# A change to a kernel

A Trainium2 kernel in Tile. Each change is traced through the code before it is run; then its result is given, and at the end why.

## The inputs

From the reference program:

~~~python
D_MODEL = 1024
BATCH = 1
SEQ = 256
DEPTH = 2
H_A = 8
D_A = 64
H_I = 4
D_I = 64
TOPK_MAX = 256
H_B = 4
D_B = 64
D_FF = 2816
CONV_W = 3
PLE_DIM = 256
ROPE_THETA = 10000.0
Q_BLOCK = 128
EPS = 1e-6
W_A = H_A * D_A
W_B = H_B * 2 * D_B
N_IN = W_A + D_A + D_A + H_I * D_I + D_I + H_I + 2 * (H_B * 2 * D_B) + W_B + 2 * D_MODEL
kernel_name = 'hybrid_dsa_diffattn_convffn_ple'
_drawn_inputs = setup_inputs
def setup_inputs(seed: int = 0) -> dict:
    key = jax.random.key(seed)
    ks = jax.random.split(key, 24)
    f32 = jnp.float32
    def nrm(k, shape, scale):
        return jax.random.normal(k, shape, f32) * scale
    def gain(k, shape):
        return 1.0 + 0.05 * jax.random.normal(k, shape, f32)
    return {
        'x': nrm(ks[0], (BATCH, SEQ, D_MODEL), 1.0),
        'p': nrm(ks[1], (DEPTH, BATCH, SEQ, PLE_DIM), 1.0),
        'g_mix_norm': gain(ks[2], (DEPTH, D_MODEL)),
        'w_in': nrm(ks[3], (DEPTH, D_MODEL, N_IN), D_MODEL ** -0.5),
        'g_qa': gain(ks[4], (DEPTH, D_A)),
        'g_ka': gain(ks[5], (DEPTH, D_A)),
        'g_qb': gain(ks[6], (DEPTH, D_B)),
        'g_kb': gain(ks[7], (DEPTH, D_B)),
        'lam_q1': nrm(ks[8], (DEPTH, D_B), 0.1),
        'lam_k1': nrm(ks[9], (DEPTH, D_B), 0.1),
        'lam_q2': nrm(ks[10], (DEPTH, D_B), 0.1),
        'lam_k2': nrm(ks[11], (DEPTH, D_B), 0.1),
        'g_subln': gain(ks[12], (DEPTH, 2 * D_B)),
        'w_branch_a': nrm(ks[13], (DEPTH, W_A, D_MODEL), W_A ** -0.5),
        'w_branch_b': nrm(ks[14], (DEPTH, W_B, D_MODEL), W_B ** -0.5),
        'w_out': nrm(ks[15], (DEPTH, D_MODEL, D_MODEL), D_MODEL ** -0.5),
        'g_ffn_norm': gain(ks[16], (DEPTH, D_MODEL)),
        'w_up': nrm(ks[17], (DEPTH, D_MODEL, 2 * D_FF), D_MODEL ** -0.5),
        'conv_w': nrm(ks[18], (DEPTH, CONV_W, 2 * D_FF), CONV_W ** -0.5),
        'conv_b': nrm(ks[19], (DEPTH, 2 * D_FF), 0.02),
        'w_down': nrm(ks[20], (DEPTH, D_FF, D_MODEL), D_FF ** -0.5),
        'g_ple_norm': gain(ks[21], (DEPTH, D_MODEL)),
        'w_ple_gate': nrm(ks[22], (DEPTH, D_MODEL, D_MODEL), D_MODEL ** -0.5),
        'w_ple_proj': nrm(ks[23], (DEPTH, PLE_DIM, D_MODEL), PLE_DIM ** -0.5),
    }
def setup_inputs(seed=0):
    import zlib
    import numpy as np
    out = dict(_drawn_inputs(seed))
    spreads = {}
    factors = {'g_qa': 6.04,
     'g_ka': 5.461,
     'lam_q1': 3.551,
     'lam_k2': 3.165,
     'conv_b': 2.766,
     'g_ple_norm': 4.495}
    for name, (base, spread) in spreads.items():
        noise = np.random.default_rng([zlib.crc32(name.encode()), seed]).standard_normal(out[name].shape)
        drawn = base * np.exp(spread * noise) if base else spread * noise
        out[name] = __import__('jax').numpy.asarray(drawn.astype(out[name].dtype))
    for name, factor in factors.items():
        out[name] = (out[name] * factor).astype(out[name].dtype)
    return out
~~~

## The kernel

This version passes the check below.

~~~python
import math
from contextlib import ExitStack
import concourse.bass as bass
import concourse.tile as tile
from concourse import mybir
from concourse.masks import make_identity
from concourse._compat import with_exitstack
F32 = mybir.dt.float32
F32R = mybir.dt.float32r
AF = mybir.ActivationFunctionType
ALU = mybir.AluOpType
AX = mybir.AxisListType
PSUM = bass.MemoryType.PSUM
P = 128
L = 256
D = 1024
DEPTH = 2
DFF = 2816
NF = DFF // P
KD = D // P
TOPK = 64
EPS = 1e-6
NEG = -1.0e30
SENT = -3.0e38
SENT_T = -2.0e38
C_IDX, C_QA, C_QB, C_KB, C_VB, C_G, C_BR, C_OUT, C_UP, C_DN, C_PG, C_PP = (
    0, 2, 4, 6, 8, 10, 18, 22, 26, 48, 59, 63)
NCHUNK = 64
N_IDX = 452
PREFETCH = 3
@with_exitstack
def decoder_kernel(ctx: ExitStack, tc: tile.TileContext, x, pT, ws, fc, tb, rope, out):
    nc = tc.nc
    const = ctx.enter_context(tc.tile_pool(name="const", bufs=1))
    wpool = ctx.enter_context(tc.tile_pool(name="wpool", bufs=1))
    blk = ctx.enter_context(tc.tile_pool(name="blk", bufs=8))
    sm = ctx.enter_context(tc.tile_pool(name="sm", bufs=2))
    T2 = dict(tag="t2", bufs=10)
    F4 = dict(tag="f4", bufs=3)
    ps_acc = ctx.enter_context(tc.tile_pool(name="ps_acc", bufs=4, space=PSUM))
    ps_tp = ctx.enter_context(tc.tile_pool(name="ps_tp", bufs=4, space=PSUM))
    h = const.tile([P, 2, D], F32, name="h")
    for i in range(2):
        nc.sync.dma_start(h[:, i, :], x[i * P:(i + 1) * P, :])
    nload = [0]
    ready = {}
    def load(idx):
        l, c = divmod(idx, NCHUNK)
        raw = wpool.tile([P, 2048], F32, name="raw", bufs=2)
        nc.sync.dma_start(raw, ws[l, c])
        wh = wpool.tile([P, 2048], F32R, name="wh", bufs=4)
        wl = wpool.tile([P, 2048], F32R, name="wl", bufs=4)
        nc.scalar.activation(wh, raw, AF.Copy)
        nc.vector.tensor_sub(wl, raw, wh.bitcast(F32))
        ready[idx] = (wh, wl)
    def chunk(l, c):
        idx = l * NCHUNK + c
        while nload[0] < min(idx + PREFETCH, DEPTH * NCHUNK):
            load(nload[0])
            nload[0] += 1
        return ready.pop(idx)
    fcs = []
    for l in range(DEPTH):
        f = const.tile([P, 201], F32, name=f"fc{l}")
        nc.scalar.dma_start(f, fc[l])
        fcs.append(f)
    rp = const.tile([P, 2, 2, 64], F32, name="rp")
    nc.scalar.dma_start(rp, rope)
    ident = const.tile([P, P], F32, name="ident")
    make_identity(nc, ident)
    cm = const.tile([P, L], F32, name="cm")
    nc.gpsimd.memset(cm, 0.0)
    nc.gpsimd.affine_select(out=cm[:, P:], in_=cm[:, P:], compare_op=ALU.is_ge, fill=NEG, base=0,
                            pattern=[[-1, P]], channel_multiplier=1)
    mhalf = const.tile([P, 8], F32, name="mhalf")
    nc.gpsimd.memset(mhalf, -0.5)
    def rpow(dst, src, mul, add):
        n = src.shape[1]
        t = sm.tile([P, 8], F32, name="pw", bufs=4)
        nc.gpsimd.tensor_scalar(t[:, :n], src, mul, add, op0=ALU.mult, op1=ALU.add)
        nc.gpsimd.tensor_tensor(dst, t[:, :n], mhalf[:, :n], op=ALU.pow)
    def row_rstd():
        rs = sm.tile([P, 2], F32, name="rstd", bufs=2)
        for i in range(2):
            ss = sm.tile([P, 1], F32, name="ss", bufs=2)
            junk = sm.tile([P, D], F32, name="junk", **F4)
            nc.scalar.activation(junk, h[:, i, :], AF.Square, accum_out=ss)
            rpow(rs[:, i:i + 1], ss, 1.0 / D, EPS)
        return rs
    def split_T(srcs, nk, scale, hi, lo):
        for k0 in range(0, nk, 2):
            pt = ps_tp.tile([P, 2, L], F32, name="tp")
            for j in range(2):
                for i in range(2):
                    nc.tensor.transpose(pt[:, j, i * P:(i + 1) * P],
                                        srcs[i][:, (k0 + j) * P:(k0 + j + 1) * P], ident)
            s = scale(k0)
            if s is None or isinstance(s, float):
                s = 1.0 if s is None else s
                nc.scalar.activation(hi[:, k0:k0 + 2, :], pt, AF.Copy, scale=s)
                nc.vector.scalar_tensor_tensor(lo[:, k0:k0 + 2, :], pt, s, hi[:, k0:k0 + 2, :].bitcast(F32),
                                               op0=ALU.mult, op1=ALU.subtract)
            else:
                for j in range(2):
                    s = scale(k0 + j)
                    nc.scalar.activation(hi[:, k0 + j, :], pt[:, j, :], AF.Copy, scale=s)
                    nc.vector.scalar_tensor_tensor(lo[:, k0 + j, :], pt[:, j, :], s,
                                                   hi[:, k0 + j, :].bitcast(F32),
                                                   op0=ALU.mult, op1=ALU.subtract)
    def hl(name):
        return (blk.tile([P, 8, L], F32R, tag="blk", name=name + "h"),
                blk.tile([P, 8, L], F32R, tag="blk", name=name + "l"))
    def gemm_a(xh, xl, ks, weights, n, evict):
        acc = [ps_acc.tile([P, 512], F32, name="acc") for _ in range(2)]
        for q, k in enumerate(ks):
            wh, wl = weights(q)
            for i in range(2):
                a, b = xh[:, k, i * P:(i + 1) * P], xl[:, k, i * P:(i + 1) * P]
                o = acc[i][:, :n]
                nc.tensor.matmul(o, a, wh, start=q == 0, stop=False)
                nc.tensor.matmul(o, a, wl, start=False, stop=False)
                nc.tensor.matmul(o, b, wh, start=False, stop=q == len(ks) - 1)
        for i in range(2):
            evict(i, acc[i])
    def stream(l, c0, n=512, per=4):
        cur = {}
        def w(q):
            c, r = divmod(q, per)
            if c not in cur:
                cur.clear()
                cur[c] = chunk(l, c0 + c)
            wh, wl = cur[c]
            return wh[:, r * 512:r * 512 + n], wl[:, r * 512:r * 512 + n]
        return w
    for l in range(DEPTH):
        lam_init = 0.8 - 0.6 * math.exp(-0.3 * l)
        f = fcs[l]
        t = sm.tile([P, 512], F32, name="tbl", **T2)
        nc.scalar.dma_start(t, tb[l])
        g_mix, g_ffn, g_ple = f[:, 0:8], f[:, 8:16], f[:, 16:24]
        cw = f[:, 24:200].rearrange("p (f c) -> p f c", c=4)
        gsub = sm.tile([P, 1], F32, name="gsub")
        nc.vector.tensor_scalar(gsub, f[:, 200:201], 1.0 - lam_init, None, op0=ALU.mult)
        lm = sm.tile([P, 4], F32, name="lm")
        lj = sm.tile([P, 2, 64], F32, name="lj")
        lv = t[:, 256:512].rearrange("p (a b) -> p a b", b=64)
        nc.vector.tensor_mul(lj, lv[:, 0:2, :], lv[:, 2:4, :])
        nc.vector.reduce_sum(lm[:, 0:2], lj, axis=AX.X)
        nc.scalar.activation(lm[:, 2:4], lm[:, 0:2], AF.Exp)
        nlam = sm.tile([P, 1], F32, name="nlam")
        nc.vector.tensor_sub(nlam, lm[:, 3:4], lm[:, 2:3])
        nc.vector.tensor_scalar(nlam, nlam, -lam_init, None, op0=ALU.add)
        rt = {}
        for gi, nm in enumerate(("qa", "ka", "qb", "kb")):
            tabs = sm.tile([P, 2, 2, 64], F32, name=f"rt_{nm}", bufs=1)
            g = t[:, gi * 64:(gi + 1) * 64]
            for i in range(2):
                nc.vector.tensor_mul(tabs[:, i, 0, :], rp[:, i, 0, :], g)
                for a, b in ((0, 32), (32, 0)):
                    nc.vector.tensor_mul(tabs[:, i, 1, a:a + 32], rp[:, i, 1, a:a + 32], g[:, b:b + 32])
            rt[nm] = tabs
        rt["i"] = rp
        rs = row_rstd()
        uh, ul = hl("u")
        split_T([h[:, 0, :], h[:, 1, :]], KD, lambda k: g_mix[:, k:k + 1], uh, ul)
        rsh = sm.tile([P, 2], F32, name="rsh")
        nc.vector.tensor_scalar(rsh, rs, 0.5, None, op0=ALU.mult)
        def project(c0, n, name):
            pr = [sm.tile([P, 512], F32, name=f"pr{name}", **T2) for _ in range(2)]
            def ev(i, acc):
                nc.scalar.activation(pr[i][:, :n], acc[:, :n], AF.Copy, scale=rs[:, i:i + 1])
            gemm_a(uh, ul, range(KD), stream(l, c0, n), n, ev)
            return pr
        def rope_rows(dst, src, n, tabs, i, dup=False):
            m1 = sm.tile([P, 8, 64], F32, name="m1", **T2)[:, :n, :]
            m2 = sm.tile([P, 8, 64], F32, name="m2", **T2)[:, :n, :]
            tA = tabs[:, i, 0, :].unsqueeze(1)
            nc.vector.tensor_mul(m1, src, tA.broadcast_to([P, n, 64]))
            for a, b in ((0, 32), (32, 0)):
                tB = tabs[:, i, 1, a:a + 32].unsqueeze(1)
                nc.vector.tensor_mul(m2[:, :, a:a + 32], src[:, :, b:b + 32], tB.broadcast_to([P, n, 32]))
            if dup:
                nc.vector.tensor_add(dst, m1.broadcast_to([P, 2, 64]), m2.broadcast_to([P, 2, 64]))
            else:
                nc.vector.tensor_add(dst, m1, m2)
        def head_ss(src, n):
            sq = sm.tile([P, 8, 64], F32, name="sq", **T2)[:, :n, :]
            ss = sm.tile([P, 8], F32, name="hss", bufs=3)
            nc.scalar.activation(sq, src, AF.Square)
            nc.vector.reduce_sum(ss[:, :n], sq, axis=AX.X)
            return ss[:, :n]
        def transposed(srcs, nb, dst):
            for b0 in range(0, nb, 2):
                n = min(2, nb - b0)
                pt = ps_tp.tile([P, 2, L], F32, name="tp")
                for j in range(n):
                    for i in range(2):
                        nc.tensor.transpose(pt[:, j, i * P:(i + 1) * P],
                                            srcs[i][:, (b0 + j) * P:(b0 + j + 1) * P], ident)
                nc.scalar.activation(dst[:, b0:b0 + n, :], pt[:, :n, :], AF.Copy)
        pi = project(C_IDX, N_IDX, "i")
        kk = []
        iq = []
        for i in range(2):
            v = pi[i]
            kki = sm.tile([P, 4, 64], F32, name="kk")
            rope_rows(kki[:, 0:2, :], v[:, 0:64].unsqueeze(1), 1, rt["ka"], i, dup=True)
            rope_rows(kki[:, 2:4, :], v[:, 384:448].unsqueeze(1), 1, rt["i"], i, dup=True)
            rk = sm.tile([P, 1], F32, name="rk")
            rpow(rk, head_ss(v[:, 0:64].unsqueeze(1), 1), 1.0 / 64, EPS)
            nc.vector.tensor_scalar(kki[:, 0:2, :], kki[:, 0:2, :], rk, None, op0=ALU.mult)
            kk.append(kki.rearrange("p a b -> p (a b)"))
            iqi = sm.tile([P, 4, 64], F32, name="iq")
            rope_rows(iqi, v[:, 128:384].rearrange("p (a b) -> p a b", b=64), 4, rt["i"], i)
            iq.append(iqi.rearrange("p a b -> p (a b)"))
        kT = sm.tile([P, 2, L], F32, name="kT", bufs=1)
        transposed(kk, 2, kT)
        iqT = sm.tile([P, 2, L], F32, name="iqT", **T2)
        transposed(iq, 2, iqT)
        mask = []
        for i in range(2):
            S = P * (i + 1)
            cmi = cm[:, 256 - S:]
            rel = sm.tile([P, 4, L], F32, name="rel", **F4)[:, :, :S]
            for r in range(2):
                ps = ps_tp.tile([P, 2, L], F32, name="tp")
                for b in range(2):
                    nc.tensor.matmul(ps[:, b, :S], iqT[r * 64:(r + 1) * 64, b, i * P:(i + 1) * P],
                                     kT[r * 64:(r + 1) * 64, 1, :S], start=True, stop=True)
                nc.scalar.activation(rel[:, r:4:2, :], ps[:, :, :S], AF.Relu)
            wv = sm.tile([P, 4], F32, name="wv")
            nc.vector.tensor_scalar(wv, pi[i][:, 448:452], 0.0625, None, op0=ALU.mult)
            sc = sm.tile([P, L], F32, name="sc")[:, :S]
            nc.vector.scalar_tensor_tensor(sc, rel[:, 0, :], wv[:, 0:1], cmi, op0=ALU.mult, op1=ALU.add)
            for hh in range(1, 4):
                nc.vector.scalar_tensor_tensor(sc, rel[:, hh, :], wv[:, hh:hh + 1], sc,
                                               op0=ALU.mult, op1=ALU.add)
            m8 = sm.tile([P, 8], F32, name="m8")
            for _ in range(TOPK // 8):
                nc.vector.max(m8, sc)
                nc.vector.match_replace(sc, m8, sc, SENT)
            mk = sm.tile([P, L], F32, name=f"mk{i}", bufs=1)[:, :S]
            nc.vector.tensor_scalar(mk, sc, SENT_T, NEG, op0=ALU.is_gt, op1=ALU.mult)
            if i == 0:
                nc.vector.tensor_add(mk, mk, cmi)
            mask.append(mk)
        def maps(qT, kTf, i, mk, rq, post):
            S = P * (i + 1)
            mx = sm.tile([P, 2, 4], F32, name="mx")
            nb = sm.tile([P, 2, 4], F32, name="nb")
            sums = sm.tile([P, 2, 4], F32, name="sums")
            rqv = rq.rearrange("p (b r) -> p r b", r=2)
            pe = blk.tile([P, 8, L], F32, tag="blk", name="pe")[:, :, :S]
            for hq in range(2):
                lgs = []
                for r in range(2):
                    ps = ps_tp.tile([P, 2, L], F32, name="tp")
                    for m in range(2):
                        b = 2 * hq + m
                        nc.tensor.matmul(ps[:, m, :S], qT[r * 64:(r + 1) * 64, b, i * P:(i + 1) * P],
                                         kTf(r, b)[:, :S], start=True, stop=True)
                    lg = sm.tile([P, 2, L], F32, name="lg", **T2)[:, :, :S]
                    nc.vector.tensor_add(lg, ps[:, :, :S], mk.unsqueeze(1).broadcast_to([P, 2, S]))
                    nc.vector.reduce_max(mx[:, r, 2 * hq:2 * hq + 2], lg, axis=AX.X)
                    lgs.append(lg)
                hs = slice(2 * hq, 2 * hq + 2)
                nc.vector.scalar_tensor_tensor(nb[:, :, hs], mx[:, :, hs], -1.0, rqv[:, :, hs],
                                               op0=ALU.mult, op1=ALU.mult)
                for r in range(2):
                    for m in range(2):
                        b = 2 * hq + m
                        nc.scalar.activation(pe[:, 2 * b + r, :], lgs[r][:, m, :], AF.Exp,
                                             bias=nb[:, r, b:b + 1], scale=rqv[:, r, b:b + 1],
                                             accum_out=sums[:, r, b:b + 1])
            return pe, sums
        def ptrans(src, nh, i):
            nb = i + 1
            dst = blk.tile([P, 16, P], F32, tag="blk", name="pt")
            n = nh * nb
            for a in range(0, n, 4):
                pt = ps_tp.tile([P, 4, P], F32, name="tp")
                for j in range(min(4, n - a)):
                    hh, sb = divmod(a + j, nb)
                    nc.tensor.transpose(pt[:, j, :], src[:, hh, sb * P:(sb + 1) * P], ident)
                nc.scalar.activation(dst[:, a:a + 4, :], pt, AF.Copy)
            return dst
        pq = project(C_QA, 512, "q")
        qr, rq = [], []
        for i in range(2):
            v = pq[i].rearrange("p (a b) -> p a b", b=64)
            q = sm.tile([P, 512], F32, name="qr", **T2)
            rope_rows(q.rearrange("p (a b) -> p a b", b=64), v, 8, rt["qa"], i)
            r_ = sm.tile([P, 8], F32, name="rq", bufs=4)
            rpow(r_, head_ss(v, 8), 1.0, 64 * EPS)
            qr.append(q)
            rq.append(r_)
        qaT = sm.tile([P, 4, L], F32, name="qaT", **F4)
        transposed(qr, 4, qaT)
        ob2 = blk.tile([P, 2, D], F32, tag="blk", name="ob2")
        obf = [ob2[:, i, :] for i in range(2)]
        for i in range(2):
            pe, sums = maps(qaT, lambda r, b: kT[r * 64:(r + 1) * 64, 0, :], i, mask[i], rq[i], None)
            pt = ptrans(pe, 8, i)
            po = ps_tp.tile([P, 8, 64], F32, name="tp")
            for hh in range(8):
                for sb in range(i + 1):
                    nc.tensor.matmul(po[:, hh, :], pt[:, hh * (i + 1) + sb, :], pi[sb][:, 64:128],
                                     start=sb == 0, stop=sb == i)
            rcp = sm.tile([P, 2, 4], F32, name="rcp")
            nc.vector.reciprocal(rcp, sums)
            nc.vector.tensor_mul(obf[i][:, 0:512].rearrange("p (b r c) -> p b r c", r=2, c=64),
                                 po.rearrange("p (b r) c -> p b r c", r=2),
                                 rcp.rearrange("p r b -> p b r").unsqueeze(3).broadcast_to([P, 4, 2, 64]))
        pq = project(C_QB, 512, "q")
        qr, rq = [], []
        for i in range(2):
            v = pq[i].rearrange("p (a b) -> p a b", b=64)
            q = sm.tile([P, 512], F32, name="qr", **T2)
            rope_rows(q.rearrange("p (a b) -> p a b", b=64), v, 8, rt["qb"], i)
            r_ = sm.tile([P, 8], F32, name="rq", bufs=4)
            rpow(r_, head_ss(v, 8), 1.0, 64 * EPS)
            qr.append(q)
            rq.append(r_)
        qbT = sm.tile([P, 4, L], F32, name="qbT", **F4)
        transposed(qr, 4, qbT)
        pk = project(C_KB, 512, "q")
        kr = []
        for i in range(2):
            v = pk[i].rearrange("p (a b) -> p a b", b=64)
            k_ = sm.tile([P, 512], F32, name="qr", **T2)
            k3 = k_.rearrange("p (a b) -> p a b", b=64)
            rope_rows(k3, v, 8, rt["kb"], i)
            r_ = sm.tile([P, 8], F32, name="rkb")
            rpow(r_, head_ss(v, 8), 1.0 / 64, EPS)
            nc.vector.tensor_mul(k3, k3, r_.unsqueeze(2).broadcast_to([P, 8, 64]))
            kr.append(k_)
        kbT = sm.tile([P, 4, L], F32, name="kbT", **F4)
        transposed(kr, 4, kbT)
        vb = project(C_VB, 512, "v")
        for i in range(2):
            pe, sums = maps(qbT, lambda r, b: kbT[r * 64:(r + 1) * 64, b, :], i, cm[:, P - i * P:],
                            rq[i], None)
            rcp = sm.tile([P, 2, 4], F32, name="rcp")
            nc.vector.reciprocal(rcp, sums)
            cf = sm.tile([P, 4], F32, name="cf")
            nc.vector.scalar_tensor_tensor(cf, rcp[:, 1, :], nlam, sums[:, 0, :], op0=ALU.mult, op1=ALU.mult)
            for hh in range(4):
                nc.vector.scalar_tensor_tensor(pe[:, 2 * hh, :], pe[:, 2 * hh + 1, :], cf[:, hh:hh + 1],
                                               pe[:, 2 * hh, :], op0=ALU.mult, op1=ALU.add)
            pt = ptrans(pe[:, 0:8:2, :], 4, i)
            po = ps_tp.tile([P, 4, P], F32, name="tp")
            for hh in range(4):
                for sb in range(i + 1):
                    nc.tensor.matmul(po[:, hh, :], pt[:, hh * (i + 1) + sb, :],
                                     vb[sb][:, hh * P:(hh + 1) * P], start=sb == 0, stop=sb == i)
            sq = sm.tile([P, 4, P], F32, name="sq", **T2)
            ss = sm.tile([P, 4], F32, name="oss")
            nc.scalar.activation(sq, po, AF.Square)
            nc.vector.reduce_sum(ss, sq, axis=AX.X)
            r1 = rcp[:, 0, :]
            for _ in range(2):
                nc.vector.tensor_mul(ss, ss, r1)
            ff = sm.tile([P, 4], F32, name="ff")
            rpow(ff, ss, 1.0 / P, EPS)
            nc.vector.tensor_mul(ff, ff, r1)
            nc.vector.tensor_mul(obf[i][:, 512:].rearrange("p (b c) -> p b c", c=P), po,
                                 ff.unsqueeze(2).broadcast_to([P, 4, P]))
        tg = [blk.tile([P, 2, D], F32, tag="blk", name=f"tg{g}") for g in range(2)]
        for g in range(2):
            for hf in range(2):
                def ev(i, acc):
                    nc.scalar.activation(tg[g][:, i, hf * 512:(hf + 1) * 512], acc, AF.Tanh,
                                         scale=rsh[:, i:i + 1])
                gemm_a(uh, ul, range(KD), stream(l, C_G + 4 * g + 2 * hf), 512, ev)
        oh, ol = hl("o")
        split_T(obf, 8, lambda k: 1.0 if k < 4 else gsub, oh, ol)
        mix = [blk.tile([P, 2, D], F32, tag="blk", name="mix")][0]
        for hf in range(2):
            cs = slice(hf * 512, (hf + 1) * 512)
            def ev_a(i, acc):
                nc.vector.scalar_tensor_tensor(mix[:, i, cs], tg[0][:, i, cs], 1.0, acc,
                                               op0=ALU.add, op1=ALU.mult)
            gemm_a(oh, ol, range(4), stream(l, C_BR + 2 * hf), 512, ev_a)
            def ev_b(i, acc):
                nc.vector.scalar_tensor_tensor(tg[1][:, i, cs], tg[1][:, i, cs], 1.0, acc,
                                               op0=ALU.add, op1=ALU.mult)
                nc.vector.tensor_add(mix[:, i, cs], mix[:, i, cs], tg[1][:, i, cs])
            gemm_a(oh, ol, range(4, 8), stream(l, C_BR + 2 * hf + 1), 512, ev_b)
        mh, ml = hl("m")
        split_T([mix[:, 0, :], mix[:, 1, :]], KD, lambda k: 0.5, mh, ml)
        for hf in range(2):
            cs = slice(hf * 512, (hf + 1) * 512)
            def ev(i, acc):
                nc.vector.tensor_add(h[:, i, cs], h[:, i, cs], acc)
            gemm_a(mh, ml, range(KD), stream(l, C_OUT + 2 * hf), 512, ev)
        rs = row_rstd()
        un = blk.tile([P, 2, D], F32, tag="blk", name="un")
        for i in range(2):
            nc.vector.tensor_scalar(un[:, i, :], h[:, i, :], rs[:, i:i + 1], None, op0=ALU.mult)
        uh, ul = hl("u")
        split_T([un[:, 0, :], un[:, 1, :]], KD, lambda k: g_ffn[:, k:k + 1], uh, ul)
        gh, gl = [], []
        for fb in range(NF):
            wh, wl = chunk(l, C_UP + fb)
            wh = wh.rearrange("p (k s f) -> p k s f", s=2, f=P)
            wl = wl.rearrange("p (k s f) -> p k s f", s=2, f=P)
            cc = []
            for s in range(2):
                pu = ps_tp.tile([P, 512], F32, name="tp")[:, :L]
                for k in range(KD):
                    nc.tensor.matmul(pu, wh[:, k, s, :], uh[:, k, :], start=k == 0, stop=False)
                    nc.tensor.matmul(pu, wh[:, k, s, :], ul[:, k, :], start=False, stop=False)
                    nc.tensor.matmul(pu, wl[:, k, s, :], uh[:, k, :], start=False, stop=k == KD - 1)
                c = sm.tile([P, L], F32, name="cv", **T2)
                w = cw[:, s * NF + fb, :]
                nc.scalar.activation(c, pu, AF.Identity, bias=w[:, 3:4], scale=w[:, 2:3])
                for sh in (1, 2):
                    nc.vector.scalar_tensor_tensor(c[:, sh:], pu[:, :L - sh], w[:, 2 - sh:3 - sh], c[:, sh:],
                                                   op0=ALU.mult, op1=ALU.add)
                cc.append(c)
            nc.scalar.activation(cc[0], cc[0], AF.Gelu_apprx_tanh)
            nc.vector.tensor_mul(cc[1], cc[1], cc[0])
            if fb % 8 == 0:
                a, b = hl("g")
                gh.append(a)
                gl.append(b)
            nc.scalar.activation(gh[-1][:, fb % 8, :], cc[1], AF.Copy)
            nc.vector.tensor_sub(gl[-1][:, fb % 8, :], cc[1], gh[-1][:, fb % 8, :].bitcast(F32))
        dn = {}
        def wdn(c):
            if c not in dn:
                dn[c] = chunk(l, C_DN + c)
            return dn[c]
        for hf in range(2):
            cs = slice(hf * 512, (hf + 1) * 512)
            acc = [ps_acc.tile([P, 512], F32, name="acc") for _ in range(2)]
            for k in range(NF):
                c, r = divmod(hf * NF + k, 4)
                wh, wl = wdn(c)
                wh, wl = wh[:, r * 512:(r + 1) * 512], wl[:, r * 512:(r + 1) * 512]
                for i in range(2):
                    a = gh[k // 8][:, k % 8, i * P:(i + 1) * P]
                    b = gl[k // 8][:, k % 8, i * P:(i + 1) * P]
                    nc.tensor.matmul(acc[i], a, wh, start=k == 0, stop=False)
                    nc.tensor.matmul(acc[i], a, wl, start=False, stop=False)
                    nc.tensor.matmul(acc[i], b, wh, start=False, stop=k == NF - 1)
            for i in range(2):
                nc.vector.tensor_add(h[:, i, cs], h[:, i, cs], acc[i])
        rs = row_rstd()
        nc.vector.tensor_scalar(rs, rs, 0.5, None, op0=ALU.mult)
        uh, ul = hl("u")
        split_T([h[:, 0, :], h[:, 1, :]], KD, lambda k: g_ple[:, k:k + 1], uh, ul)
        sg = blk.tile([P, 2, D], F32, tag="blk", name="sg")
        for hf in range(2):
            def ev(i, acc):
                nc.scalar.activation(sg[:, i, hf * 512:(hf + 1) * 512], acc, AF.Tanh, scale=rs[:, i:i + 1])
            gemm_a(uh, ul, range(KD), stream(l, C_PG + 2 * hf), 512, ev)
        px = sm.tile([P, 2, L], F32, name="px", **T2)
        nc.scalar.dma_start(px, pT[l])
        ph = sm.tile([P, 2, L], F32R, name="ph", **T2)
        pl = sm.tile([P, 2, L], F32R, name="pl", **T2)
        nc.scalar.activation(ph, px, AF.Copy)
        nc.vector.tensor_sub(pl, px, ph.bitcast(F32))
        wh, wl = chunk(l, C_PP)
        for hf in range(2):
            cs = slice(hf * 512, (hf + 1) * 512)
            def ev(i, acc):
                nc.vector.scalar_tensor_tensor(sg[:, i, cs], sg[:, i, cs], 1.0, acc, op0=ALU.add, op1=ALU.mult)
                nc.vector.scalar_tensor_tensor(h[:, i, cs], sg[:, i, cs], 0.5, h[:, i, cs],
                                               op0=ALU.mult, op1=ALU.add)
            gemm_a(ph, pl, range(2),
                   lambda q: (wh[:, (2 * hf + q) * 512:(2 * hf + q + 1) * 512],
                              wl[:, (2 * hf + q) * 512:(2 * hf + q + 1) * 512]), 512, ev)
    for i in range(2):
        nc.sync.dma_start(out[i * P:(i + 1) * P, :], h[:, i, :])
def _layout(np, inp):
    def kc(w):
        return w.reshape(w.shape[0] // P, P, w.shape[1])
    def a_chunks(w):
        k, n = w.shape
        w = kc(w).reshape(k // P, P, n // 512, 512).transpose(2, 0, 1, 3)
        w = w.reshape(-1, P, 512)
        return w.reshape(-1, 4, P, 512).transpose(0, 2, 1, 3).reshape(-1, P, 2048)
    ws = []
    for l in range(DEPTH):
        w_in = inp["w_in"][l]
        parts = []
        wi = np.concatenate([w_in[:, 512:964], np.zeros((D, 512 - N_IDX), np.float32)], axis=1)
        parts.append(a_chunks(wi))
        for c0, c1 in ((0, 512), (964, 1476), (1476, 1988), (1988, 2500), (2500, 3524), (3524, 4548)):
            parts.append(a_chunks(w_in[:, c0:c1]))
        a, b = a_chunks(inp["w_branch_a"][l]), a_chunks(inp["w_branch_b"][l])
        parts += [a[0:1], b[0:1], a[1:2], b[1:2]]
        parts.append(a_chunks(inp["w_out"][l]))
        up = inp["w_up"][l].reshape(KD, P, 2, NF, P).transpose(3, 1, 0, 2, 4)
        parts.append(up.reshape(NF, P, 2048))
        parts.append(a_chunks(inp["w_down"][l]))
        parts.append(a_chunks(inp["w_ple_gate"][l]))
        parts.append(a_chunks(inp["w_ple_proj"][l]))
        ws.append(np.concatenate(parts, axis=0))
    ws = np.stack(ws)
    fc = []
    tb = []
    for l in range(DEPTH):
        cw = np.concatenate([inp["conv_w"][l], inp["conv_b"][l][None]], axis=0)
        cw = cw.reshape(4, 2 * NF, P).transpose(2, 1, 0).reshape(P, -1)
        gs = [inp[k][l].reshape(KD, P).T for k in ("g_mix_norm", "g_ffn_norm", "g_ple_norm")]
        fc.append(np.concatenate(gs + [cw, inp["g_subln"][l].reshape(P, 1)], axis=1))
        row = np.concatenate([inp[k][l] for k in ("g_qa", "g_ka", "g_qb", "g_kb",
                                                  "lam_q1", "lam_q2", "lam_k1", "lam_k2")])
        tb.append(np.broadcast_to(row[None], (P, 512)))
    pT = inp["p"][:, 0].transpose(0, 2, 1).reshape(DEPTH, 2, P, L).transpose(0, 2, 1, 3)
    inv = (1.0 / (np.float32(10000.0) ** (np.arange(0, 64, 2, dtype=np.float32) / np.float32(64)))).astype(np.float32)
    ang = np.arange(L, dtype=np.float32)[:, None] * inv[None, :]
    c, s = np.cos(ang).astype(np.float32), np.sin(ang).astype(np.float32)
    rope = np.stack([np.concatenate([c, c], 1), np.concatenate([-s, s], 1)], axis=1)
    rope = rope.reshape(2, P, 2, 64).transpose(1, 0, 2, 3)
    return {"x": inp["x"][0], "pT": pT, "ws": ws, "fc": np.stack(fc), "tb": np.stack(tb), "rope": rope}
def kernel(**inputs):
    import numpy as np
    import concourse.bacc as bacc
    from concourse.bass_utils import run_bass_kernel_spmd
    inp = {k: np.asarray(v) for k, v in inputs.items()}
    nc = bacc.Bacc("TRN2", target_bir_lowering=False, num_devices=1)
    arrays, args = {}, []
    for name, a in _layout(np, inp).items():
        a = np.ascontiguousarray(a)
        arrays[name] = a
        args.append(nc.dram_tensor(name, a.shape, mybir.dt.from_np(a.dtype), kind="ExternalInput").ap())
    out = nc.dram_tensor("out", (L, D), F32, kind="ExternalOutput").ap()
    with tile.TileContext(nc) as tc:
        decoder_kernel(tc, *args, out)
    r = run_bass_kernel_spmd(nc, [arrays], core_ids=[0])
    return r.results[0]["out"].reshape(1, L, D)
~~~

## The check

Each version is built for the chip and then run in the instruction-level simulator with its race detector on. The run must end, and the outputs must be finite and agree with the reference within bounds. A version can fail by a data race, a semaphore race, a deadlock, NaN or inf, wrong values, a read of memory that it has not written, or a refusal by the build. The simulator fills memory that was never written with NaN and refuses most reads of bytes that still belong to an earlier tile. Tile gives a tile its slot at its first write; tiles of one tag take their slots in the order in which the code first writes them, while other ready work may be reordered; a deadlock over slots is found when the kernel is built.

## Change 1, to the kernel above

~~~diff
--- before.py
+++ after.py
@@ -23,8 +23,8 @@
 NEG = -1.0e30
 SENT = -3.0e38
 SENT_T = -2.0e38
-C_IDX, C_QA, C_QB, C_KB, C_VB, C_G, C_BR, C_OUT, C_UP, C_DN, C_PG, C_PP = (
-    0, 2, 4, 6, 8, 10, 18, 22, 26, 48, 59, 63)
+C_IDX, C_QB, C_KB, C_VB, C_QA, C_G, C_BR, C_OUT, C_PP, C_UP, C_DN, C_PG = (
+    0, 2, 4, 6, 8, 10, 18, 22, 26, 27, 49, 60)
 NCHUNK = 64
 N_IDX = 452
 PREFETCH = 3
@@ -40,19 +40,27 @@
     ps_acc = ctx.enter_context(tc.tile_pool(name="ps_acc", bufs=4, space=PSUM))
     ps_tp = ctx.enter_context(tc.tile_pool(name="ps_tp", bufs=4, space=PSUM))
     h = const.tile([P, 2, D], F32, name="h")
-    for i in range(2):
-        nc.sync.dma_start(h[:, i, :], x[i * P:(i + 1) * P, :])
+    HALF = [slice(0, 512), slice(512, D)]
+    xv = x.rearrange("(i p) d -> p i d", p=P)
+    nc.sync.dma_start(h[:, :, HALF[0]], xv[:, :, HALF[0]])
     nload = [0]
     ready = {}
     def load(idx):
         l, c = divmod(idx, NCHUNK)
         raw = wpool.tile([P, 2048], F32, name="raw", bufs=2)
-        nc.sync.dma_start(raw, ws[l, c])
         wh = wpool.tile([P, 2048], F32R, name="wh", bufs=4)
         wl = wpool.tile([P, 2048], F32R, name="wl", bufs=4)
-        nc.scalar.activation(wh, raw, AF.Copy)
-        nc.vector.tensor_sub(wl, raw, wh.bitcast(F32))
+        step = 512 if idx == 0 else 2048
+        for a in range(0, 2048, step):
+            nc.sync.dma_start(raw[:, a:a + step], ws[l, c][:, a:a + step])
+        if idx == 0:
+            nc.sync.dma_start(h[:, :, HALF[1]], xv[:, :, HALF[1]])
+        for a in range(0, 2048, step):
+            nc.scalar.activation(wh[:, a:a + step], raw[:, a:a + step], AF.Copy)
+            nc.vector.tensor_sub(wl[:, a:a + step], raw[:, a:a + step], wh[:, a:a + step].bitcast(F32))
         ready[idx] = (wh, wl)
+    load(0)
+    nload[0] = 1
     def chunk(l, c):
         idx = l * NCHUNK + c
         while nload[0] < min(idx + PREFETCH, DEPTH * NCHUNK):
@@ -79,16 +87,21 @@
         t = sm.tile([P, 8], F32, name="pw", bufs=4)
         nc.gpsimd.tensor_scalar(t[:, :n], src, mul, add, op0=ALU.mult, op1=ALU.add)
         nc.gpsimd.tensor_tensor(dst, t[:, :n], mhalf[:, :n], op=ALU.pow)
-    def row_rstd():
+    def sq_half(ss, hf):
+        for i in range(2):
+            junk = sm.tile([P, 512], F32, name="junk", **T2)
+            nc.scalar.activation(junk, h[:, i, HALF[hf]], AF.Square, scale=1.0 / 32, accum_out=ss[hf][:, i:i + 1])
+    def new_ss():
+        return [sm.tile([P, 2], F32, name=f"ss{a}") for a in range(2)]
+    def rstd(ss):
         rs = sm.tile([P, 2], F32, name="rstd", bufs=2)
-        for i in range(2):
-            ss = sm.tile([P, 1], F32, name="ss", bufs=2)
-            junk = sm.tile([P, D], F32, name="junk", **F4)
-            nc.scalar.activation(junk, h[:, i, :], AF.Square, accum_out=ss)
-            rpow(rs[:, i:i + 1], ss, 1.0 / D, EPS)
+        t = sm.tile([P, 2], F32, name="sst", bufs=2)
+        nc.gpsimd.tensor_scalar(t, ss[0], 1.0, EPS, op0=ALU.mult, op1=ALU.add)
+        nc.gpsimd.tensor_tensor(t, t, ss[1], op=ALU.add)
+        nc.gpsimd.tensor_tensor(rs, t, mhalf[:, :2], op=ALU.pow)
         return rs
-    def split_T(srcs, nk, scale, hi, lo):
-        for k0 in range(0, nk, 2):
+    def split_T(srcs, ks, scale, hi, lo):
+        for k0 in range(ks[0], ks[-1] + 1, 2):
             pt = ps_tp.tile([P, 2, L], F32, name="tp")
             for j in range(2):
                 for i in range(2):
@@ -132,6 +145,7 @@
             wh, wl = cur[c]
             return wh[:, r * 512:r * 512 + n], wl[:, r * 512:r * 512 + n]
         return w
+    HALVES = [range(0, 4), range(4, 8)]
     for l in range(DEPTH):
         lam_init = 0.8 - 0.6 * math.exp(-0.3 * l)
         f = fcs[l]
@@ -160,9 +174,16 @@
                     nc.vector.tensor_mul(tabs[:, i, 1, a:a + 32], rp[:, i, 1, a:a + 32], g[:, b:b + 32])
             rt[nm] = tabs
         rt["i"] = rp
-        rs = row_rstd()
-        uh, ul = hl("u")
-        split_T([h[:, 0, :], h[:, 1, :]], KD, lambda k: g_mix[:, k:k + 1], uh, ul)
+        if l == 0:
+            ss = new_ss()
+            uh, ul = hl("u")
+            for hf in range(2):
+                hs = HALVES[hf]
+                split_T([h[:, 0, :], h[:, 1, :]], hs, lambda k: g_mix[:, k:k + 1], uh, ul)
+                sq_half(ss, hf)
+        else:
+            uh, ul, ss = nxt
+        rs = rstd(ss)
         rsh = sm.tile([P, 2], F32, name="rsh")
         nc.vector.tensor_scalar(rsh, rs, 0.5, None, op0=ALU.mult)
         def project(c0, n, name):
@@ -217,33 +238,6 @@
         transposed(kk, 2, kT)
         iqT = sm.tile([P, 2, L], F32, name="iqT", **T2)
         transposed(iq, 2, iqT)
-        mask = []
-        for i in range(2):
-            S = P * (i + 1)
-            cmi = cm[:, 256 - S:]
-            rel = sm.tile([P, 4, L], F32, name="rel", **F4)[:, :, :S]
-            for r in range(2):
-                ps = ps_tp.tile([P, 2, L], F32, name="tp")
-                for b in range(2):
-                    nc.tensor.matmul(ps[:, b, :S], iqT[r * 64:(r + 1) * 64, b, i * P:(i + 1) * P],
-                                     kT[r * 64:(r + 1) * 64, 1, :S], start=True, stop=True)
-                nc.scalar.activation(rel[:, r:4:2, :], ps[:, :, :S], AF.Relu)
-            wv = sm.tile([P, 4], F32, name="wv")
-            nc.vector.tensor_scalar(wv, pi[i][:, 448:452], 0.0625, None, op0=ALU.mult)
-            sc = sm.tile([P, L], F32, name="sc")[:, :S]
-            nc.vector.scalar_tensor_tensor(sc, rel[:, 0, :], wv[:, 0:1], cmi, op0=ALU.mult, op1=ALU.add)
-            for hh in range(1, 4):
-                nc.vector.scalar_tensor_tensor(sc, rel[:, hh, :], wv[:, hh:hh + 1], sc,
-                                               op0=ALU.mult, op1=ALU.add)
-            m8 = sm.tile([P, 8], F32, name="m8")
-            for _ in range(TOPK // 8):
-                nc.vector.max(m8, sc)
-                nc.vector.match_replace(sc, m8, sc, SENT)
-            mk = sm.tile([P, L], F32, name=f"mk{i}", bufs=1)[:, :S]
-            nc.vector.tensor_scalar(mk, sc, SENT_T, NEG, op0=ALU.is_gt, op1=ALU.mult)
-            if i == 0:
-                nc.vector.tensor_add(mk, mk, cmi)
-            mask.append(mk)
         def maps(qT, kTf, i, mk, rq, post):
             S = P * (i + 1)
             mx = sm.tile([P, 2, 4], F32, name="mx")
@@ -284,33 +278,6 @@
                     nc.tensor.transpose(pt[:, j, :], src[:, hh, sb * P:(sb + 1) * P], ident)
                 nc.scalar.activation(dst[:, a:a + 4, :], pt, AF.Copy)
             return dst
-        pq = project(C_QA, 512, "q")
-        qr, rq = [], []
-        for i in range(2):
-            v = pq[i].rearrange("p (a b) -> p a b", b=64)
-            q = sm.tile([P, 512], F32, name="qr", **T2)
-            rope_rows(q.rearrange("p (a b) -> p a b", b=64), v, 8, rt["qa"], i)
-            r_ = sm.tile([P, 8], F32, name="rq", bufs=4)
-            rpow(r_, head_ss(v, 8), 1.0, 64 * EPS)
-            qr.append(q)
-            rq.append(r_)
-        qaT = sm.tile([P, 4, L], F32, name="qaT", **F4)
-        transposed(qr, 4, qaT)
-        ob2 = blk.tile([P, 2, D], F32, tag="blk", name="ob2")
-        obf = [ob2[:, i, :] for i in range(2)]
-        for i in range(2):
-            pe, sums = maps(qaT, lambda r, b: kT[r * 64:(r + 1) * 64, 0, :], i, mask[i], rq[i], None)
-            pt = ptrans(pe, 8, i)
-            po = ps_tp.tile([P, 8, 64], F32, name="tp")
-            for hh in range(8):
-                for sb in range(i + 1):
-                    nc.tensor.matmul(po[:, hh, :], pt[:, hh * (i + 1) + sb, :], pi[sb][:, 64:128],
-                                     start=sb == 0, stop=sb == i)
-            rcp = sm.tile([P, 2, 4], F32, name="rcp")
-            nc.vector.reciprocal(rcp, sums)
-            nc.vector.tensor_mul(obf[i][:, 0:512].rearrange("p (b r c) -> p b r c", r=2, c=64),
-                                 po.rearrange("p (b r) c -> p b r c", r=2),
-                                 rcp.rearrange("p r b -> p b r").unsqueeze(3).broadcast_to([P, 4, 2, 64]))
         pq = project(C_QB, 512, "q")
         qr, rq = [], []
         for i in range(2):
@@ -336,7 +303,36 @@
             kr.append(k_)
         kbT = sm.tile([P, 4, L], F32, name="kbT", **F4)
         transposed(kr, 4, kbT)
+        mask = []
+        for i in range(2):
+            S = P * (i + 1)
+            cmi = cm[:, 256 - S:]
+            rel = sm.tile([P, 4, L], F32, name="rel", **F4)[:, :, :S]
+            for r in range(2):
+                ps = ps_tp.tile([P, 2, L], F32, name="tp")
+                for b in range(2):
+                    nc.tensor.matmul(ps[:, b, :S], iqT[r * 64:(r + 1) * 64, b, i * P:(i + 1) * P],
+                                     kT[r * 64:(r + 1) * 64, 1, :S], start=True, stop=True)
+                nc.scalar.activation(rel[:, r:4:2, :], ps[:, :, :S], AF.Relu)
+            wv = sm.tile([P, 4], F32, name="wv")
+            nc.vector.tensor_scalar(wv, pi[i][:, 448:452], 0.0625, None, op0=ALU.mult)
+            sc = sm.tile([P, L], F32, name="sc")[:, :S]
+            nc.vector.scalar_tensor_tensor(sc, rel[:, 0, :], wv[:, 0:1], cmi, op0=ALU.mult, op1=ALU.add)
+            for hh in range(1, 4):
+                nc.vector.scalar_tensor_tensor(sc, rel[:, hh, :], wv[:, hh:hh + 1], sc,
+                                               op0=ALU.mult, op1=ALU.add)
+            m8 = sm.tile([P, 8], F32, name="m8")
+            for _ in range(TOPK // 8):
+                nc.vector.max(m8, sc)
+                nc.vector.match_replace(sc, m8, sc, SENT)
+            mk = sm.tile([P, L], F32, name=f"mk{i}", bufs=1)[:, :S]
+            nc.vector.tensor_scalar(mk, sc, SENT_T, NEG, op0=ALU.is_gt, op1=ALU.mult)
+            if i == 0:
+                nc.vector.tensor_add(mk, mk, cmi)
+            mask.append(mk)
         vb = project(C_VB, 512, "v")
+        ob2 = blk.tile([P, 2, D], F32, tag="blk", name="ob2")
+        obf = [ob2[:, i, :] for i in range(2)]
         for i in range(2):
             pe, sums = maps(qbT, lambda r, b: kbT[r * 64:(r + 1) * 64, b, :], i, cm[:, P - i * P:],
                             rq[i], None)
@@ -365,40 +361,78 @@
             nc.vector.tensor_mul(ff, ff, r1)
             nc.vector.tensor_mul(obf[i][:, 512:].rearrange("p (b c) -> p b c", c=P), po,
                                  ff.unsqueeze(2).broadcast_to([P, 4, P]))
+        pq = project(C_QA, 512, "q")
+        qr, rq = [], []
+        for i in range(2):
+            v = pq[i].rearrange("p (a b) -> p a b", b=64)
+            q = sm.tile([P, 512], F32, name="qr", **T2)
+            rope_rows(q.rearrange("p (a b) -> p a b", b=64), v, 8, rt["qa"], i)
+            r_ = sm.tile([P, 8], F32, name="rq", bufs=4)
+            rpow(r_, head_ss(v, 8), 1.0, 64 * EPS)
+            qr.append(q)
+            rq.append(r_)
+        qaT = sm.tile([P, 4, L], F32, name="qaT", **F4)
+        transposed(qr, 4, qaT)
+        for i in range(2):
+            pe, sums = maps(qaT, lambda r, b: kT[r * 64:(r + 1) * 64, 0, :], i, mask[i], rq[i], None)
+            pt = ptrans(pe, 8, i)
+            po = ps_tp.tile([P, 8, 64], F32, name="tp")
+            for hh in range(8):
+                for sb in range(i + 1):
+                    nc.tensor.matmul(po[:, hh, :], pt[:, hh * (i + 1) + sb, :], pi[sb][:, 64:128],
+                                     start=sb == 0, stop=sb == i)
+            rcp = sm.tile([P, 2, 4], F32, name="rcp")
+            nc.vector.reciprocal(rcp, sums)
+            nc.vector.tensor_mul(obf[i][:, 0:512].rearrange("p (b r c) -> p b r c", r=2, c=64),
+                                 po.rearrange("p (b r) c -> p b r c", r=2),
+                                 rcp.rearrange("p r b -> p b r").unsqueeze(3).broadcast_to([P, 4, 2, 64]))
         tg = [blk.tile([P, 2, D], F32, tag="blk", name=f"tg{g}") for g in range(2)]
-        for g in range(2):
+        for g in (1, 0):
             for hf in range(2):
                 def ev(i, acc):
-                    nc.scalar.activation(tg[g][:, i, hf * 512:(hf + 1) * 512], acc, AF.Tanh,
-                                         scale=rsh[:, i:i + 1])
-                gemm_a(uh, ul, range(KD), stream(l, C_G + 4 * g + 2 * hf), 512, ev)
+                    nc.scalar.activation(tg[g][:, i, HALF[hf]], acc, AF.Tanh, scale=rsh[:, i:i + 1])
+                gemm_a(uh, ul, range(KD), stream(l, C_G + 4 * (1 - g) + 2 * hf), 512, ev)
         oh, ol = hl("o")
-        split_T(obf, 8, lambda k: 1.0 if k < 4 else gsub, oh, ol)
-        mix = [blk.tile([P, 2, D], F32, tag="blk", name="mix")][0]
-        for hf in range(2):
-            cs = slice(hf * 512, (hf + 1) * 512)
+        split_T(obf, HALVES[1], lambda k: gsub, oh, ol)
+        for hf in range(2):
+            def ev_b(i, acc):
+                o = tg[1][:, i, HALF[hf]]
+                nc.vector.scalar_tensor_tensor(o, o, 1.0, acc, op0=ALU.add, op1=ALU.mult)
+            gemm_a(oh, ol, range(4, 8), stream(l, C_BR + hf), 512, ev_b)
+        split_T(obf, HALVES[0], lambda k: 1.0, oh, ol)
+        mh, ml = hl("m")
+        for hf in range(2):
             def ev_a(i, acc):
-                nc.vector.scalar_tensor_tensor(mix[:, i, cs], tg[0][:, i, cs], 1.0, acc,
-                                               op0=ALU.add, op1=ALU.mult)
-            gemm_a(oh, ol, range(4), stream(l, C_BR + 2 * hf), 512, ev_a)
-            def ev_b(i, acc):
-                nc.vector.scalar_tensor_tensor(tg[1][:, i, cs], tg[1][:, i, cs], 1.0, acc,
-                                               op0=ALU.add, op1=ALU.mult)
-                nc.vector.tensor_add(mix[:, i, cs], mix[:, i, cs], tg[1][:, i, cs])
-            gemm_a(oh, ol, range(4, 8), stream(l, C_BR + 2 * hf + 1), 512, ev_b)
-        mh, ml = hl("m")
-        split_T([mix[:, 0, :], mix[:, 1, :]], KD, lambda k: 0.5, mh, ml)
-        for hf in range(2):
-            cs = slice(hf * 512, (hf + 1) * 512)
+                o = tg[0][:, i, HALF[hf]]
+                nc.vector.scalar_tensor_tensor(o, o, 1.0, acc, op0=ALU.add, op1=ALU.mult)
+                nc.vector.tensor_add(o, o, tg[1][:, i, HALF[hf]])
+            gemm_a(oh, ol, range(4), stream(l, C_BR + 2 + hf), 512, ev_a)
+            split_T([tg[0][:, 0, :], tg[0][:, 1, :]], HALVES[hf], lambda k: 0.5, mh, ml)
+        px = sm.tile([P, 2, L], F32, name="px", **T2)
+        nc.scalar.dma_start(px, pT[l])
+        ph = sm.tile([P, 2, L], F32R, name="ph", **T2)
+        pl = sm.tile([P, 2, L], F32R, name="pl", **T2)
+        nc.scalar.activation(ph, px, AF.Copy)
+        nc.vector.tensor_sub(pl, px, ph.bitcast(F32))
+        ss = new_ss()
+        for hf in range(2):
             def ev(i, acc):
-                nc.vector.tensor_add(h[:, i, cs], h[:, i, cs], acc)
+                nc.vector.tensor_add(h[:, i, HALF[hf]], h[:, i, HALF[hf]], acc)
             gemm_a(mh, ml, range(KD), stream(l, C_OUT + 2 * hf), 512, ev)
-        rs = row_rstd()
+            sq_half(ss, hf)
+        rs = rstd(ss)
         un = blk.tile([P, 2, D], F32, tag="blk", name="un")
-        for i in range(2):
-            nc.vector.tensor_scalar(un[:, i, :], h[:, i, :], rs[:, i:i + 1], None, op0=ALU.mult)
         uh, ul = hl("u")
-        split_T([un[:, 0, :], un[:, 1, :]], KD, lambda k: g_ffn[:, k:k + 1], uh, ul)
+        for hf in range(2):
+            for i in range(2):
+                nc.vector.tensor_scalar(un[:, i, HALF[hf]], h[:, i, HALF[hf]], rs[:, i:i + 1], None, op0=ALU.mult)
+            split_T([un[:, 0, :], un[:, 1, :]], HALVES[hf], lambda k: g_ffn[:, k:k + 1], uh, ul)
+        pp = blk.tile([P, 2, D], F32, tag="blk", name="pp")
+        pw = stream(l, C_PP)
+        for hf in range(2):
+            def ev(i, acc):
+                nc.scalar.activation(pp[:, i, HALF[hf]], acc, AF.Copy, scale=0.5)
+            gemm_a(ph, pl, range(2), lambda q: pw(2 * hf + q), 512, ev)
         gh, gl = [], []
         for fb in range(NF):
             wh, wl = chunk(l, C_UP + fb)
@@ -446,33 +480,30 @@
                     nc.tensor.matmul(acc[i], b, wh, start=False, stop=k == NF - 1)
             for i in range(2):
                 nc.vector.tensor_add(h[:, i, cs], h[:, i, cs], acc[i])
-        rs = row_rstd()
+            if hf == 0:
+                ss = new_ss()
+                uh, ul = hl("u")
+            split_T([h[:, 0, :], h[:, 1, :]], HALVES[hf], lambda k: g_ple[:, k:k + 1], uh, ul)
+            sq_half(ss, hf)
+        rs = rstd(ss)
         nc.vector.tensor_scalar(rs, rs, 0.5, None, op0=ALU.mult)
-        uh, ul = hl("u")
-        split_T([h[:, 0, :], h[:, 1, :]], KD, lambda k: g_ple[:, k:k + 1], uh, ul)
-        sg = blk.tile([P, 2, D], F32, tag="blk", name="sg")
+        last = l == DEPTH - 1
+        if not last:
+            g_nxt = fcs[l + 1][:, 0:8]
+            nxt = (*hl("u"), new_ss())
         for hf in range(2):
             def ev(i, acc):
-                nc.scalar.activation(sg[:, i, hf * 512:(hf + 1) * 512], acc, AF.Tanh, scale=rs[:, i:i + 1])
+                hv = h[:, i, HALF[hf]]
+                sg = sm.tile([P, 512], F32, name="sg", **T2)
+                nc.scalar.activation(sg, acc, AF.Tanh, scale=rs[:, i:i + 1])
+                nc.vector.scalar_tensor_tensor(sg, sg, 1.0, pp[:, i, HALF[hf]], op0=ALU.add, op1=ALU.mult)
+                nc.vector.tensor_add(hv, hv, sg)
+                if last:
+                    nc.sync.dma_start(out[i * P:(i + 1) * P, HALF[hf]], hv)
             gemm_a(uh, ul, range(KD), stream(l, C_PG + 2 * hf), 512, ev)
-        px = sm.tile([P, 2, L], F32, name="px", **T2)
-        nc.scalar.dma_start(px, pT[l])
-        ph = sm.tile([P, 2, L], F32R, name="ph", **T2)
-        pl = sm.tile([P, 2, L], F32R, name="pl", **T2)
-        nc.scalar.activation(ph, px, AF.Copy)
-        nc.vector.tensor_sub(pl, px, ph.bitcast(F32))
-        wh, wl = chunk(l, C_PP)
-        for hf in range(2):
-            cs = slice(hf * 512, (hf + 1) * 512)
-            def ev(i, acc):
-                nc.vector.scalar_tensor_tensor(sg[:, i, cs], sg[:, i, cs], 1.0, acc, op0=ALU.add, op1=ALU.mult)
-                nc.vector.scalar_tensor_tensor(h[:, i, cs], sg[:, i, cs], 0.5, h[:, i, cs],
-                                               op0=ALU.mult, op1=ALU.add)
-            gemm_a(ph, pl, range(2),
-                   lambda q: (wh[:, (2 * hf + q) * 512:(2 * hf + q + 1) * 512],
-                              wl[:, (2 * hf + q) * 512:(2 * hf + q + 1) * 512]), 512, ev)
-    for i in range(2):
-        nc.sync.dma_start(out[i * P:(i + 1) * P, :], h[:, i, :])
+            if not last:
+                split_T([h[:, 0, :], h[:, 1, :]], HALVES[hf], lambda k: g_nxt[:, k:k + 1], *nxt[:2])
+                sq_half(nxt[2], hf)
 def _layout(np, inp):
     def kc(w):
         return w.reshape(w.shape[0] // P, P, w.shape[1])
@@ -487,16 +518,16 @@
         parts = []
         wi = np.concatenate([w_in[:, 512:964], np.zeros((D, 512 - N_IDX), np.float32)], axis=1)
         parts.append(a_chunks(wi))
-        for c0, c1 in ((0, 512), (964, 1476), (1476, 1988), (1988, 2500), (2500, 3524), (3524, 4548)):
+        for c0, c1 in ((964, 1476), (1476, 1988), (1988, 2500), (0, 512), (3524, 4548), (2500, 3524)):
             parts.append(a_chunks(w_in[:, c0:c1]))
         a, b = a_chunks(inp["w_branch_a"][l]), a_chunks(inp["w_branch_b"][l])
-        parts += [a[0:1], b[0:1], a[1:2], b[1:2]]
+        parts += [b, a]
         parts.append(a_chunks(inp["w_out"][l]))
+        parts.append(a_chunks(inp["w_ple_proj"][l]))
         up = inp["w_up"][l].reshape(KD, P, 2, NF, P).transpose(3, 1, 0, 2, 4)
         parts.append(up.reshape(NF, P, 2048))
         parts.append(a_chunks(inp["w_down"][l]))
         parts.append(a_chunks(inp["w_ple_gate"][l]))
-        parts.append(a_chunks(inp["w_ple_proj"][l]))
         ws.append(np.concatenate(parts, axis=0))
     ws = np.stack(ws)
     fc = []
~~~

### Trace

1. The hunks in order.
 - Chunk constants: `C_*` renumbered, with QA moved after VB and PP before UP.
 - `h` load split into column halves. `load(0)` hoisted, with 512-column pieces of `raw`, `wh`, `wl`.
 - `row_rstd` replaced by `sq_half`, `new_ss`, `rstd` (new tags `ss0`, `ss1`, `sst`; `junk` moves from `f4` to `t2`).
 - `split_T` takes a range of k.
 - Layer start uses `nxt` when `l` is 1.
 - The mask block moves after KB, and the QA attention after the B attention.
 - Gates run in order 1, 0. Branch b runs before a, and `mix` is folded into `tg[0]`.
 - `px/ph/pl` move up. New `pp` (tag `blk`) is computed before the FFN.
 - After each down half, `split_T` and `sq_half` run. `sg` becomes a `t2` tile, and the output DMA goes by half.
 - `_layout` order changes.

2. Do chunk numbers match the layout? Per layer: idx 0-1, `(964,1476)` 2-3, `(1476,1988)` 4-5, `(1988,2500)` 6-7, `(0,512)` 8-9, `(3524,4548)` 10-13, `(2500,3524)` 14-17, b 18-19, a 20-21, out 22-25, ple_proj 26, up 27-48, down 49-59, gate 60-63. All equal the constants. Gate g=1 reads `C_G + 4 * (1 - g)` = 10, the 3524 columns, which were gate 1 before. Branch b half hf is chunk 18+hf, and a is 20+hf. The order of use is IDX, QB, KB, VB, QA, G, BR, OUT, PP, UP, DN, PG, which is rising. `pw(2 * hf + q)` gives r 0..3 of one cached chunk; `a_chunks` stores column half outermost, so hf=1 starts at r=2. Closed.

3. Is `load(0)` complete before use? Four trips, a = 0, 512, 1024, 1536, each write `raw`, `wh`, `wl`; together they cover 2048 columns. `nload[0] = 1` makes `chunk(0,0)` load 1 and 2 only, and entry 0 is in `ready`. `h` gets both halves: `HALF[0]` before, `HALF[1]` inside `load(0)`. `xv` is `p i d`, the layout of `h`, with partitions in dim 0. Closed by the two DMA lines.

4. Is the norm unchanged? `scale=1.0 / 32` makes Square give h²/1024, summed per half into column i of `ss[hf]`. Both columns are written for both hf before `rstd`. `rstd` forms (ss0+EPS)+ss1 and raises it to -0.5, the old formula up to rounding. `tensor_scalar`, add and pow run on GpSimd over SBUF only, each core on its own partitions. `mhalf[:, :2]` is filled before any call. `ss0` and `ss1` have two slots; the PLE sums are read by `rstd` before the next pair is first written. Closed.

5. Are all `oh`, `ol`, `mh`, `ml` regions written before reads? `split_T(obf, HALVES[1], ...)` runs k0 = 4, 6 and writes 4..7; the b GEMM reads `range(4, 8)`. `HALVES[0]` writes 0..3 before the a GEMM. obf columns 512: come from the B attention, :512 from QA, both earlier. For `mh`, hf=0 finishes columns 0..511 of `tg[0]` before k 0..3 are transposed, and hf=1 the rest. The value is (tanh0+1)·a + (tanh1+1)·b, scaled 0.5, as before. PLE: `pp` holds 0.5·proj, `sg` is (tanh+1)·pp, added to `h`. Same value.

6. Do rebound names mislead? `rq` is rebound in the QA stage after B has used it, and tag `rq` has 4 slots. `ss` is rebound in the B attention after `rs` is formed, and again by `new_ss()`. `ev` closures run inside `gemm_a` at the same `hf`. `nxt` keeps its own u pair and sums for layer 1, with gains from `fcs[l + 1]`, loaded at the top. The loop over `g` comes after the last use of table `g`. Closed.

7. Tag `f4`, 3 slots: qbT, kbT, rel(0), rel(1), qaT. rel(0) takes the third slot and frees it after `sc`; rel(1) takes it; qaT follows. rel needs nothing from a later f4 tile. Closed. Tag `t2`, 10 slots: at QB, live are pi 2, iqT 1, pq 2, qr 2, m1, m2, sq: 10 at the widest, less in fact, since m1 and m2 end before sq is needed. B attention holds pi 2, vb 2 and lg tiles, which free themselves after Exp. `px/ph/pl` add 3 while only `junk` cycles. Closed.

8. Tag `blk`, 8 slots. Attention: u 2, ob2 1, pe and pt 2. At mix: ob2, tg 2, o 2, m 2 = 7 with u ended. Before the FFN: un, u 2, pp 1. In the FFN: pp 1, u 2, g pairs at fb = 0, 8, 16 make 6. That is 9 against 8, where the old code had 8. Does it deadlock? At fb=16 `gh[2]` takes the eighth slot, and `nc.vector.tensor_sub(gl[-1][:, fb % 8, :], ...)` has none. The next free slot is `uh` or `ul`, last read by the matmuls of fb=21, later in code.

9. Does fb=17..21 need `gl[2]`? Its matmuls read `wh`, `wl`, `uh`, `ul` and write `pu` in `ps_tp`. The eviction reads `pu` into `cv` tiles. None reads `gl[2]`, and none is a first write of a `blk` tile, so the stated first-write order of that tag does not hold them. Only the subtractions into `gl[2]` wait, and each keeps `cc[1]` alive. For fb 16..21 that is 6 `t2` slots, plus cc[0] of one or two trips: at most 8 of 10, with px, ph, pl over. `pu` is freed by its own evictions. `wh`/`wl` are freed by the up matmuls, so chunk loads go on. Other ready work may be reordered, so fb=21 completes, u frees two slots, and `gl[2]` gets one. Closed if the ready work passes the waiting subtraction, which the stated rule allows.

10. The same count after the down half 0: pp 1, g 6, new `uh` 1 = 8; the new `ul` is the ninth, while down half 1 still reads g. `split_T` for half 0 uses two `ps_tp` tiles, whose `lo` writes wait; 2 of 4 PSUM slots stay held. Half 1's matmuls need `ps_acc` (4 slots, the first two freed by the adds into `h`) and DN chunks; neither needs `ul` nor `ps_tp`. The two `junk` tiles use `t2`, now emptied of `cc`. During half 1's matmuls g frees its 6 slots pair by pair, the first pair after k = 7, and `ul` is granted. `h` columns 512: are added without touching half 0. Closed on the same rule.

11. After that: pp, u 2, nxt 2 = 5, then layer 1 holds nxt as its u. No further excess.

12. SBUF: large tiles are const 12448, wpool 81920, blk 65536, t2 20480, f4 12288, and lj, rt, kk, iq, kT, sc, mk 15360: 208032 bytes. Small tiles at 32 bytes a slot, about 41 slots: about 1312. New: `ss0`, `ss1`, `sst` six slots, less two of `ss`, 128 bytes. About 209500 against about 212,800 (the Trainium skill gives about 208 KiB usable). Fits.

13. PSUM: `pp` eviction is a ScalarE read of `acc`; both `sg` inputs are SBUF. The adds with `acc` have one PSUM operand, within the Trainium skill's limit of one PSUM tensor input per VectorE instruction. No GpSimd operand is in PSUM. Final output DMAs read `hv` after its add, and four disjoint regions cover `out`. Closed.

14. Weighing: layout, values, lifetimes and legality close. The riskiest access is the first write of `gl[2]` at fb=16 with nine `blk` tiles wanted; it closes because the fb=17..21 matmuls neither read `gl[2]` nor take a `blk` slot, and 10 `t2` slots cover the held `cc[1]`. If the scheduler did not pass the waiting write, a build-time deadlock would come first. The forecast is a pass.

Verdict before the run: it passes the check (chance of passing: 73 in 100).

### Result

The version passed the check.

## Why change 1 passed

A near version read memory that it had not written, or went out of bounds:

~~~text
RuntimeError: Attempt to read data for sbuf tensor h_73 (id: 6) accessed memory that's uninitialized
~~~

From that version to this one:

~~~diff
--- before.py
+++ after.py
@@ -60,4 +60,6 @@
             nc.vector.tensor_sub(wl[:, a:a + step], raw[:, a:a + step], wh[:, a:a + step].bitcast(F32))
         ready[idx] = (wh, wl)
+    load(0)
+    nload[0] = 1
     def chunk(l, c):
         idx = l * NCHUNK + c
@@ -558,5 +560,5 @@
         args.append(nc.dram_tensor(name, a.shape, mybir.dt.from_np(a.dtype), kind="ExternalInput").ap())
     out = nc.dram_tensor("out", (L, D), F32, kind="ExternalOutput").ap()
-    with tile.TileContext(nc, schedule_with_timeline_sim=True) as tc:
+    with tile.TileContext(nc) as tc:
         decoder_kernel(tc, *args, out)
     r = run_bass_kernel_spmd(nc, [arrays], core_ids=[0])
~~~

The easiest place to break was the second half of `h`. `nc.sync.dma_start(h[:, :, HALF[1]], xv[:, :, HALF[1]])` now stands inside `load`, under `if idx == 0:`. Layer 0 reads those columns at once. With `hf` = 1, `split_T` transposes k 4 to 7 and `sq_half(ss, 1)` squares columns 512 to 1023, both ahead of `project(C_IDX, N_IDX, "i")`, whose `chunk(0, 0)` is otherwise the first caller of `load`.

`load(0)` and `nload[0] = 1`, placed before `chunk` is defined, trace the write ahead of those reads, and Tile orders the reads behind it. `nload[0] = 1` also keeps `chunk` from loading chunk 0 twice.

The near version lacks those two lines, so the write comes later in the code than the reads, leaving nothing earlier for them to wait on. Its message names `h_73` as read while uninitialized, likely by the first Square of columns 512 on. The near version also passes `schedule_with_timeline_sim=True`; the missing write accounts for the message without it.

The rule comes from the code and the message: in straight Tile code like this kernel's, outside run-time loops and critical sections, a read of a tile sees only writes traced before it. The `blk` excess of nine tiles against eight also builds, as this run shows.

On a chip. No chip run of this version is shown, and a pass in the simulator leaves that open.

The trace in hindsight. Step 3 decided it: it quoted `load(0)` and found that both halves of `h` are written, but left unnamed the reads that come before the first `chunk` call. Step 14 ranked `gl[2]` as the riskiest place instead.

Step 12 is false in "about 41 slots": the small tags of the old kernel come to 45 slots, 1440 bytes. With the six new and two removed there are 49, 1568 bytes, so with the large tiles as the trace counts them the total is 209600 bytes against about 212,800, and it still fits.

Steps 8 to 10 rested on the stated reordering rule for the ninth `blk` tile. The build's success settles that doubt and the space one: the passing version has the nine-tile excess, without deadlock.

To carry over. When a load of part of a tile is moved into a helper that is called on demand, find the first read of that part in code order and check that the helper has already been called there.
